# A change to a kernel

A Trainium2 kernel in Tile for eight cores. Each change is traced through the code before it is run; then its result is given, and at the end why.

## The inputs

From the reference program:

~~~python
D_MODEL = 1024
BATCH = 1
SEQ = 512
DEPTH = 1
GLA_HEADS = 4
GLA_DK = 128
GLA_DV = 256
GLA_RANK = 16
GLA_TAU = 16.0
GLA_CHUNK = 64
MOBA_HEADS = 8
MOBA_DH = 64
MOBA_BLOCK = 256
MOBA_TOPK = 3
MOBA_Q_CHUNK = 16
REL_BUCKETS = 32
REL_MAX_DIST = 128
D_FF = 2816
CONV_W = 3
EPS = 1e-6
N_BRANCHES = 2
NEG_INF = -1e30
GLA_QK_W = GLA_HEADS * GLA_DK
GLA_V_W = GLA_HEADS * GLA_DV
MOBA_W = MOBA_HEADS * MOBA_DH
IN_SPLITS = (GLA_QK_W, GLA_QK_W, GLA_V_W, GLA_V_W, GLA_RANK, MOBA_W, MOBA_W, MOBA_W, N_BRANCHES * D_MODEL)
D_IN = 2 * GLA_QK_W + 2 * GLA_V_W + GLA_RANK + 3 * MOBA_W + N_BRANCHES * D_MODEL
kernel_name = 'gla_moba_gated_hybrid'
_drawn_inputs = setup_float32
def setup_float32(seed: int = 0) -> dict:
    key = jax.random.key(0)
    ks = jax.random.split(key, 16)
    def nrm(k, shape, scale):
        return jax.random.normal(k, shape, jnp.float32) * scale
    return {
        'x': nrm(ks[0], (BATCH, SEQ, D_MODEL), 1.0),
        'rel_bias': nrm(ks[1], (REL_BUCKETS, MOBA_HEADS), 0.5),
        'norm_mix': 1.0 + nrm(ks[2], (DEPTH, D_MODEL), 0.05),
        'w_in': nrm(ks[3], (DEPTH, D_MODEL, D_IN), D_MODEL ** -0.5),
        'w_lr_up': nrm(ks[4], (DEPTH, GLA_RANK, GLA_QK_W), GLA_RANK ** -0.5),
        'b_forget': 1.0 + nrm(ks[5], (DEPTH, GLA_QK_W), 0.5),
        'gla_out_norm': 1.0 + nrm(ks[6], (DEPTH, GLA_V_W), 0.05),
        'w_branch_gla': nrm(ks[7], (DEPTH, GLA_V_W, D_MODEL), GLA_V_W ** -0.5),
        'w_branch_moba': nrm(ks[8], (DEPTH, MOBA_W, D_MODEL), MOBA_W ** -0.5),
        'w_out': nrm(ks[9], (DEPTH, D_MODEL, D_MODEL), D_MODEL ** -0.5),
        'norm_ffn': 1.0 + nrm(ks[10], (DEPTH, D_MODEL), 0.05),
        'w_up': nrm(ks[11], (DEPTH, D_MODEL, 2 * D_FF), D_MODEL ** -0.5),
        'conv_w': nrm(ks[12], (DEPTH, CONV_W, 2 * D_FF), CONV_W ** -0.5),
        'conv_b': nrm(ks[13], (DEPTH, 2 * D_FF), 0.02),
        'w_down': nrm(ks[14], (DEPTH, D_FF, D_MODEL), D_FF ** -0.5),
        'norm_final': 1.0 + nrm(ks[15], (D_MODEL,), 0.05),
    }
def setup_float32(seed=0):
    import zlib
    import numpy as np
    out = dict(_drawn_inputs(seed))
    spreads = {}
    factors = {'gla_out_norm': 3.16, 'conv_b': 4.025}
    for name, (base, spread) in spreads.items():
        noise = np.random.default_rng([zlib.crc32(name.encode()), seed]).standard_normal(out[name].shape)
        drawn = base * np.exp(spread * noise) if base else spread * noise
        out[name] = jnp.asarray(drawn.astype(out[name].dtype))
    for name, factor in factors.items():
        out[name] = (out[name] * factor).astype(out[name].dtype)
    return out
def setup_inputs():
    return {k: jnp.asarray(v).astype(jnp.bfloat16) for k, v in setup_float32(0).items()}
~~~

## The kernel

This version passes the check below. Lines that stand in the diff are not repeated here, as marked.

~~~python
import numpy as np
import ml_dtypes
import concourse.bass as bass
from concourse import mybir
BF = mybir.dt.bfloat16
F32 = mybir.dt.float32
ACT = mybir.ActivationFunctionType
OP = mybir.AluOpType
AX = mybir.AxisListType
CHIP = ("core_a", "core_b", "hbm")
GROUP = [list(range(8))]
D = 1024
T = 512
FF = 352
DFF = 2816
EPS = 1e-6
O_Q, O_K, O_V, O_R, O_A, O_QB, O_KB, O_VB, O_G = 0, 512, 1024, 2048, 3072, 3088, 3600, 4112, 4624
FCH = ((0, 128), (128, 128), (256, 96))
def input_shard_spec():
    return {
        "rel_bias": (None, CHIP),
# ... lines 22 to 27 stand in the diff
    nf = np.maximum(n, 1).astype(np.float32)
    large = 16 + (np.log(nf / np.float32(16)) / np.float32(np.log(8.0)) * 16).astype(np.int32)
    return np.where(n < 16, n, np.minimum(large, 31))
def _tables():
    p = np.arange(128)
# ... lines 33 to 40 stand in the diff
    b = _bucket(dist)
    for i in range(640):
        hot[b[i] if dist[i] >= 0 else 32, i] = 1.0
    return a.astype(ml_dtypes.bfloat16), hot.astype(ml_dtypes.bfloat16)
def kernel(tc, ins, outs):
    nc = tc.nc
    out = outs[0]
    x, w_in = ins["x"], ins["w_in"]
# ... lines 49 to 143 stand in the diff
        nc.vector.memset(onec[:], 1.0)
        ones256 = S([128, 128], BF, "ones256")
        nc.vector.memset(ones256[:], 1.0 / 256)
        ones1 = S([128, 128], BF, "ones1")
        nc.vector.memset(ones1[:], 1.0)
# ... lines 149 to 206 stand in the diff
        nc.scalar.activation(z1[:], z1[:], ACT.Ln, bias=onec[:])
        z4 = S([128, T], F32, "z4")
        nc.vector.tensor_scalar(out=z4[:], in0=pz[:], scalar1=bfg, scalar2=0.0, op0=OP.add, op1=OP.min)
        nc.vector.tensor_tensor(out=z4[:], in0=z4[:], in1=z1[:], op=OP.subtract)
# ... lines 211 to 235 stand in the diff
                    nc.tensor.matmul(p[:, tt, :], hT[:, k, t * 128:(t + 1) * 128], wV[:, k, :], start=(k == 0), stop=(k == 7))
# ... lines 237 to 258 stand in the diff
                inc = cc.remote_dma_broadcast_einops(dst, src, remote_sem=cc.sems[i], repeat=pat)
                cc.wait_inc(cc.sems[i], inc, acquire=[dst])
            nmx = S([128, 4], F32, "nmx")
            sm = S([128, 4], F32, "sm")
            rsm = S([128, 4], F32, "rsm")
            P = [S([128, 128 * (i + 1)], BF, f"P{i}") for i in range(4)]
# ... lines 265 to 300 stand in the diff
                    nc.tensor.matmul(pU[par][:, t, :], ket[b:b + 64, t, :], vv[b:b + 64, t, 0:128], start=True, stop=True,
                                     tile_position=(b, 0))
            St = S([128, 8, 128], BF, "St", tag="wQ")
            nc.vector.tensor_copy(out=St[:, 1, :], in_=pU[0][:, 0, :])
# ... lines 305 to 311 stand in the diff
                    c = 2 * t + par
# ... lines 313 to 343 stand in the diff
            rms = S([128, 4, 64], F32, "rms")
            nc.scalar.activation(rms[:], pms[:], ACT.Ln, bias=eps[:])
# ... lines 346 to 447 stand in the diff
~~~

## The check

Each version is built for the chip and then run in the instruction-level simulator with its race detector on. The run must end, and the outputs must be finite and agree with the reference within bounds. A version can fail by a data race, a semaphore race, a deadlock, NaN or inf, wrong values, a read of memory that it has not written, or a refusal by the build. The simulator fills memory that was never written with NaN and refuses most reads of bytes that still belong to an earlier tile. Tile gives a tile its slot at its first write; tiles of one tag take their slots in the order in which the code first writes them, while other ready work may be reordered; a deadlock over slots is found when the kernel is built.

## Change 1, to the kernel above

~~~diff
--- before.py
+++ after.py
@@ -22,6 +22,8 @@
         "w_lr_up": (None, None, ("core_a", "core_b")),
         "b_forget": (None, ("core_a", "core_b")),
         "gla_out_norm": (None, CHIP),
+        "norm_final": ("hbm",),
+        "w_down": (None, None, "hbm"),
     }
 def _bucket(d):
     n = np.maximum(d, 0)
@@ -33,8 +35,7 @@
     ident = np.eye(128, dtype=np.float32)
     anti = ident[::-1].copy()
     mask = ((p[:, None] <= p[None, :]) & (p[:, None] // 64 == p[None, :] // 64)).astype(np.float32)
-    pair = (p[:, None] % 64 == p[None, :] % 64).astype(np.float32)
-    a = np.concatenate([ident, anti, mask, pair], axis=1)
+    a = np.concatenate([ident, anti, mask], axis=1)
     hot = np.zeros((33, 640), np.float32)
     u = np.arange(640)
     dist = 511 - u
@@ -49,95 +50,98 @@
     ca, chot = _tables()
     t_a = nc.inline_tensor(ca, name="cst_a")
     t_h = nc.inline_tensor(chot, name="cst_hot")
+    SYNC = mybir.DependencyInfo(mybir.DependencyClass.Sync, mybir.DependencyReason.DATA)
+    NOSYNC = mybir.DependencyInfo(mybir.DependencyClass.NoSync, mybir.DependencyReason.DATA)
+    def after(i, j, info=None):
+        tc.add_manual_dep(i.ins, j.ins.name, info or SYNC, reason="order")
     with (
         tc.sbuf_pool(name="sb", bufs=1) as sb,
-        tc.psum_pool(name="ps", bufs=8) as pp,
+        tc.psum_pool(name="pg", bufs=4) as pg,
+        tc.psum_pool(name="pm", bufs=4) as pm,
         tc.tile_pool(name="dr", bufs=1, space=bass.MemoryType.DRAM) as dr,
     ):
-        def ps(shape, dt=F32):
-            return pp.tile(shape, dt, name="ps")
+        def G(shape, dt=F32):
+            return pg.tile(shape, dt, name="g")
+        def M(shape, dt=F32):
+            return pm.tile(shape, dt, name="m")
         def S(shape, dt, name, tag=None):
             return sb.tile(shape, dt, name=name, tag=tag or name)
-        nc.scalar.preload_act_table_set("natural_log_exp_and_others")
+        hot = S([33, 640], BF, "hot")
+        nc.scalar.dma_start(out=hot[:], in_=t_h[:, :])
+        relb = S([33, 1], BF, "relb")
+        nc.vector.memset(relb[:], -1e30)
+        nc.scalar.dma_start(out=relb[0:32, :], in_=ins["rel_bias"][:, :])
         xt = S([128, 4, D], BF, "xt")
         for t in range(4):
             nc.sync.dma_start(out=xt[:, t, :], in_=x[0, t * 128:(t + 1) * 128, :])
-        cst = S([128, 4, 128], BF, "cst")
-        nc.gpsimd.dma_start(out=cst[:], in_=t_a[:, :].rearrange("p (a b) -> p a b", a=4))
-        ident, anti, mask, pair = (cst[:, i, :] for i in range(4))
+        cst = S([128, 3, 128], BF, "cst")
+        nc.scalar.dma_start(out=cst[:], in_=t_a[:, :].rearrange("p (a b) -> p a b", a=3))
+        ident, anti, mask = (cst[:, i, :] for i in range(3))
         vr = S([18, 128], BF, "vr")
-        nc.gpsimd.dma_start(out=vr[0:8, :], in_=ins["norm_mix"][0].rearrange("(a b) -> a b", b=128))
+        nc.scalar.dma_start(out=vr[0:8, :], in_=ins["norm_mix"][0].rearrange("(a b) -> a b", b=128))
+        nc.scalar.preload_act_table_set("natural_log_exp_and_others")
         nc.gpsimd.dma_start(out=vr[8:16, :], in_=ins["norm_ffn"][0].rearrange("(a b) -> a b", b=128))
         nc.gpsimd.dma_start(out=vr[16:17, :], in_=ins["b_forget"][:, :])
         nc.gpsimd.dma_start(out=vr[17:18, :], in_=ins["gla_out_norm"][:, :])
-        hot = S([33, 640], BF, "hot")
-        nc.gpsimd.dma_start(out=hot[:], in_=t_h[:, :])
-        relb = S([33, 1], BF, "relb")
-        nc.vector.memset(relb[:], -1e30)
-        nc.gpsimd.dma_start(out=relb[0:32, :], in_=ins["rel_bias"][:, :])
         wlr = S([80, 128], BF, "wlr")
         nc.gpsimd.dma_start(out=wlr[64:80, :], in_=ins["w_lr_up"][0])
         pid = nc.sync.partition_id()
         half = nc.sync.snap(pid // 2)
+        ppid = nc.gpsimd.partition_id()
+        pgrp = nc.gpsimd.snap(ppid // 2 * 2)
+        phh = nc.gpsimd.snap(ppid % 2)
         wv = w_in[0].rearrange("(k p) n -> p k n", p=128)
-        def wload(name, parts):
-            n = sum(w for _, w in parts)
-            t = S([128, 8, n], BF, name)
-            o = 0
-            for off, w in parts:
-                nc.sync.dma_start(out=t[:, :, o:o + w], in_=wv[:, :, off])
-                o += w
-            return t
         wA = S([128, 8, 80], BF, "wA")
         nc.sync.dma_start(out=wA[:, :, 64:80], in_=wv[:, :, O_A:O_A + 16])
         nc.sync.dma_start(out=wA[:, :, 0:64], in_=wv[:, :, bass.ds(pid * 64 + O_QB, 64)])
+        chain = []
         def wslice(name, off, w):
             t = S([128, 8, w], BF, name)
-            nc.sync.dma_start(out=t[:], in_=wv[:, :, bass.ds(off, w)])
+            chain.append(nc.sync.dma_start(out=t[:], in_=wv[:, :, bass.ds(off, w)]))
             return t
         wK = wslice("wK", half * 128 + O_K, 128)
+        wKB = wslice("wKB", pid * 64 + O_KB, 64)
         wQ = wslice("wQ", half * 128 + O_Q, 128)
-        wKB = wslice("wKB", pid * 64 + O_KB, 64)
         wV = S([128, 8, 192], BF, "wV")
         nc.sync.dma_start(out=wV[:, :, 0:128], in_=wv[:, :, bass.ds(pid * 128 + O_V, 128)])
         nc.sync.dma_start(out=wV[:, :, 128:192], in_=wv[:, :, bass.ds(pid * 64 + O_VB, 64)])
         wR = wslice("wR", pid * 128 + O_R, 128)
-        wGA = wslice("wGA", pid * 128 + O_G, 128)
-        wGB = wslice("wGB", pid * 128 + O_G + D, 128)
         xo = S([64, D], BF, "xo")
-        nc.sync.dma_start(out=xo[:], in_=x[0, bass.ds(pid * 64, 64), :])
+        wG = wslice("wG", pid * 256 + O_G, 256)
+        chain.append(nc.sync.dma_start(out=xo[:], in_=x[0, bass.ds(pid * 64, 64), :]))
+        def bulk(dst, src):
+            i = nc.sync.dma_start(out=dst, in_=src)
+            after(i, chain[-3])
+            chain.append(i)
         Wb = S([64, 8, D], BF, "Wb")
-        nc.sync.dma_start(out=Wb[:], in_=ins["w_branch_moba"][0].rearrange("(r p) n -> p r n", p=64))
+        vb = ins["w_branch_moba"][0].rearrange("(r p) n -> p r n", p=64)
+        for i in range(2):
+            bulk(Wb[:, 4 * i:4 * i + 4, :], vb[:, 4 * i:4 * i + 4, :])
         Wa = S([128, 8, D], BF, "Wa")
         Wo = S([128, 8, D], BF, "Wo")
         for t, src in ((Wa, "w_branch_gla"), (Wo, "w_out")):
             v = ins[src][0].rearrange("(k p) n -> p k n", p=128)
             for i in range(4):
-                nc.sync.dma_start(out=t[:, 2 * i:2 * i + 2, :], in_=v[:, 2 * i:2 * i + 2, :])
-        Wu = S([128, 8, 2 * FF], BF, "Wu")
-        vu = ins["w_up"][0].rearrange("(k p) n -> p k n", p=128)
-        for i in range(2):
-            for ab in range(2):
-                nc.sync.dma_start(
-                    out=Wu[:, 4 * i:4 * i + 4, ab * FF:(ab + 1) * FF],
-                    in_=vu[:, 4 * i:4 * i + 4, bass.ds(pid * FF + ab * DFF, FF)])
+                bulk(t[:, 2 * i:2 * i + 2, :], v[:, 2 * i:2 * i + 2, :])
         cw = S([8, FF], BF, "cw")
         for ab in range(2):
             nc.sync.dma_start(out=cw[ab * 4:ab * 4 + 3, :], in_=ins["conv_w"][0, :, bass.ds(pid * FF + ab * DFF, FF)])
             nc.sync.dma_start(out=cw[ab * 4 + 3:ab * 4 + 4, :], in_=ins["conv_b"][:, bass.ds(pid * FF + ab * DFF, FF)])
         gfin = S([128, 512], BF, "gfin")
-        for h in range(2):
-            nc.gpsimd.dma_start(out=gfin[h * 64:(h + 1) * 64, :],
-                                in_=ins["norm_final"][h * 512:(h + 1) * 512].unsqueeze(0).broadcast_to([64, 512]))
+        nc.sync.dma_start(out=gfin[:], in_=ins["norm_final"][:].unsqueeze(0).broadcast_to([128, 512]))
+        Wu = S([128, 8, 2 * FF], BF, "Wu")
+        vu = ins["w_up"][0].rearrange("(k p) n -> p k n", p=128)
+        for i in range(2):
+            for ab in range(2):
+                bulk(Wu[:, 4 * i:4 * i + 4, ab * FF:(ab + 1) * FF],
+                     vu[:, 4 * i:4 * i + 4, bass.ds(pid * FF + ab * DFF, FF)])
+        Wd = S([128, 3, 8, 512], BF, "Wd")
         vd = ins["w_down"][0].rearrange("(r f) n -> f r n", f=FF)
-        Wd = []
-        def load_wd(j):
-            f0, m = FCH[j]
-            Wd.append(S([128, 8, D], BF, f"Wd{j}", tag=("Wd0", "Wd1", "Wa")[j]))
-            for i in range(4):
-                nc.sync.dma_start(out=Wd[j][0:m, 2 * i:2 * i + 2, :], in_=vd[f0:f0 + m, 2 * i:2 * i + 2, :])
-        load_wd(0)
-        load_wd(1)
+        for j, (f0, m) in enumerate(FCH):
+            for i in range(2):
+                bulk(Wd[0:m, j, 4 * i:4 * i + 4, :], vd[f0:f0 + m, 4 * i:4 * i + 4, :])
+        zt = S([128, 512], BF, "zt")
+        nc.vector.memset(zt[:], 0.0)
         eps = S([128, 1], F32, "eps")
         nc.vector.memset(eps[:], EPS)
         onec = S([128, 1], F32, "onec")
@@ -149,58 +153,67 @@
         smask = S([128, 8, 64], F32, "smask")
         nc.gpsimd.memset(smask[:], 1.0)
         nc.gpsimd.memset(smask[:, :, 0:1], 0.0)
-        pv = ps([128, 18], BF)
-        nc.tensor.transpose(pv[:], vr[:], ident[0:18, 0:18])
-        vec = S([128, 18], F32, "vec")
-        nc.vector.tensor_copy(out=vec[:], in_=pv[:])
-        gmix, gffn, bfg, gno = vec[:, 0:8], vec[:, 8:16], vec[:, 16:17], vec[:, 17:18]
+        def warm(pool, n, dep=None):
+            w = pool([128, 512])
+            for q in range(n):
+                i = nc.tensor.matmul(w[:], zt[:, 0:128], zt[:], start=True, stop=True)
+                if dep is not None and q == 0:
+                    after(i, dep, NOSYNC)
+        warm(M, 12)
         bvec = S([1, 640], BF, "bvec")
         for o, w in ((0, 512), (512, 128)):
-            pb = ps([1, w])
+            pb = G([1, w])
             nc.tensor.matmul(pb[:], relb[:], hot[:, o:o + w], start=True, stop=True)
-            nc.scalar.copy(out=bvec[:, o:o + w], in_=pb[:])
+            nc.vector.tensor_copy(out=bvec[:, o:o + w], in_=pb[:])
         bd = dr.tile([1, 640], BF, name="bd")
         nc.gpsimd.dma_start(out=bd[:], in_=bvec[:])
         Bt = S([128, 512], BF, "Bt")
         bap = bd[:]
         nc.gpsimd.dma_start(out=Bt[:], in_=bass.AP(bap.tensor, bap.offset, [[1, 128], [1, 512]]))
-        ss = S([128, 4], F32, "ss")
+        warm(M, 12)
+        pv = G([128, 18], BF)
+        nc.tensor.transpose(pv[:], vr[:], ident[0:18, 0:18])
+        vec = S([128, 18], F32, "vec")
+        nc.vector.tensor_copy(out=vec[:], in_=pv[:])
+        gmix, gffn, bfg, gno = vec[:, 0:8], vec[:, 8:16], vec[:, 16:17], vec[:, 17:18]
+        ss = S([128, 8], F32, "ss")
         rs = S([128, 4], F32, "rs")
-        hn = xt
         junkv = S([128, D], BF, "junkv")
         junk = S([128, D], BF, "junk")
         hT = S([128, 8, T], BF, "hT")
-        pt = [ps([128, 2, T], BF) for _ in range(4)]
+        pt = [M([128, 2, T], BF) for _ in range(4)]
         for t in range(4):
-            if t % 2 == 0:
-                nc.scalar.activation(junk[:], xt[:, t, :], ACT.Square, accum_out=ss[:, t:t + 1])
-            else:
-                nc.vector.scalar_tensor_tensor(out=junkv[:], in0=xt[:, t, :], scalar=1.0, in1=xt[:, t, :],
-                                               op0=OP.mult, op1=OP.mult, accum_out=ss[:, t:t + 1])
-            nc.scalar.activation(rs[:, t:t + 1], ss[:, t:t + 1], ACT.Ln, bias=eps[:], scale=1.0 / D)
+            c = 1024 if t < 2 else 512
+            nc.scalar.activation(junk[:, 0:c], xt[:, t, 0:c], ACT.Square, accum_out=ss[:, 2 * t:2 * t + 1])
+            tot = ss[:, 2 * t:2 * t + 1]
+            if c < D:
+                nc.vector.scalar_tensor_tensor(out=junkv[:, c:D], in0=xt[:, t, c:D], scalar=1.0, in1=xt[:, t, c:D],
+                                               op0=OP.mult, op1=OP.mult, accum_out=ss[:, 2 * t + 1:2 * t + 2])
+                nc.vector.tensor_tensor(out=tot, in0=tot, in1=ss[:, 2 * t + 1:2 * t + 2], op=OP.add)
+            nc.scalar.activation(rs[:, t:t + 1], tot, ACT.Ln, bias=eps[:], scale=1.0 / D)
             nc.scalar.activation(rs[:, t:t + 1], rs[:, t:t + 1], ACT.Exp, scale=-0.5)
-            nc.vector.tensor_scalar(out=hn[:, t, :], in0=xt[:, t, :], scalar1=rs[:, t:t + 1], scalar2=None, op0=OP.mult)
+            nc.vector.tensor_scalar(out=xt[:, t, :], in0=xt[:, t, :], scalar1=rs[:, t:t + 1], scalar2=None, op0=OP.mult)
             for k in range(8):
-                nc.tensor.transpose(pt[k // 2][:, k % 2, t * 128:(t + 1) * 128], hn[:, t, k * 128:(k + 1) * 128], ident)
+                nc.tensor.transpose(pt[k // 2][:, k % 2, t * 128:(t + 1) * 128], xt[:, t, k * 128:(k + 1) * 128], ident)
         for k in range(8):
             if k % 2 == 0:
                 nc.vector.tensor_scalar(out=hT[:, k, :], in0=pt[k // 2][:, k % 2, :], scalar1=gmix[:, k:k + 1],
                                         scalar2=None, op0=OP.mult)
             else:
                 nc.scalar.activation(hT[:, k, :], pt[k // 2][:, k % 2, :], ACT.Copy, scale=gmix[:, k:k + 1])
-        def proj(w, m):
-            p = ps([128, T])
+        def proj(pool, *wm):
+            ps = [pool([128, T]) for _ in wm]
             for k in range(8):
-                nc.tensor.matmul(p[0:m, :], w[:, k, 0:m], hT[:, k, :], start=(k == 0), stop=(k == 7))
-            return p
-        pA = proj(wA, 80)
+                for p, (w, m) in zip(ps, wm):
+                    nc.tensor.matmul(p[0:m, :], w[:, k, 0:m], hT[:, k, :], start=(k == 0), stop=(k == 7))
+            return ps
+        pA, pK = proj(G, (wA, 80), (wK, 128))
         alr = S([80, T], BF, "alr")
         nc.scalar.copy(out=alr[64:80, :], in_=pA[64:80, :])
+        pz = G([128, T])
+        nc.tensor.matmul(pz[:], wlr[64:80, :], alr[64:80, :], start=True, stop=True, tile_position=(64, 0))
         qb = S([64, T], BF, "qb")
         nc.vector.tensor_scalar(out=qb[:], in0=pA[0:64, :], scalar1=0.125, scalar2=None, op0=OP.mult)
-        pK = proj(wK, 128)
-        pz = ps([128, T])
-        nc.tensor.matmul(pz[:], wlr[64:80, :], alr[64:80, :], start=True, stop=True, tile_position=(64, 0))
         z1 = S([128, T], F32, "z1")
         nc.scalar.activation(z1[:], pz[:], ACT.Abs, bias=bfg)
         nc.scalar.activation(z1[:], z1[:], ACT.Exp, scale=-1.0)
@@ -211,25 +224,25 @@
         cb = S([128, T], F32, "cb")
         nc.vector.tensor_tensor_scan(out=cb[:], data0=smask[:].rearrange("p a b -> p (a b)"), data1=z4[:],
                                      initial=0.0, op0=OP.mult, op1=OP.add)
+        (pKB,) = proj(M, (wKB, 64))
+        kb = S([64, T], BF, "kb")
+        nc.vector.tensor_copy(out=kb[:], in_=pKB[0:64, :])
+        (pQ,) = proj(G, (wQ, 128))
+        enb = S([128, T], F32, "enb")
+        nc.scalar.activation(enb[:], cb[:], ACT.Exp, scale=-1.0 / 16)
         eb = S([128, T], F32, "eb")
         nc.scalar.activation(eb[:], cb[:], ACT.Exp, scale=1.0 / 16)
-        enb = S([128, T], F32, "enb")
-        nc.scalar.activation(enb[:], cb[:], ACT.Exp, scale=-1.0 / 16)
         eb3 = eb[:].rearrange("p (c i) -> p c i", i=64)
         kd = S([128, T], BF, "kd")
         nc.vector.tensor_tensor(out=kd[:], in0=pK[:], in1=enb[:], op=OP.mult)
         ke = S([128, 8, 64], BF, "ke")
         nc.vector.tensor_tensor(out=ke[:], in0=kd[:].rearrange("p (c i) -> p c i", i=64),
                                 in1=eb3[:, :, 63:64].broadcast_to([128, 8, 64]), op=OP.mult)
-        pQ = proj(wQ, 128)
         qd = S([128, T], BF, "qd")
         nc.vector.scalar_tensor_tensor(out=qd[:], in0=pQ[:], scalar=128.0 ** -0.5, in1=eb[:], op0=OP.mult, op1=OP.mult)
-        pKB = proj(wKB, 64)
-        kb = S([64, T], BF, "kb")
-        nc.scalar.copy(out=kb[:], in_=pKB[0:64, :])
         vv = S([128, 4, 192], BF, "vv")
         for t2 in range(2):
-            p = ps([128, 2, 192])
+            p = M([128, 2, 192])
             for tt in range(2):
                 t = t2 * 2 + tt
                 for k in range(8):
@@ -237,22 +250,25 @@
             nc.scalar.copy(out=vv[:, t2 * 2:t2 * 2 + 2, :], in_=p[:])
         x1s = S([64, 8, 64], BF, "x1s")
         x1r = S([64, 8, 64], BF, "x1r")
-        x2s = S([128, 8, 3, 64], BF, "x2s")
-        x2r = S([128, 8, 3, 64], BF, "x2r")
+        xrs = S([128, 8, 64], BF, "xrs")
+        xrr = S([128, 8, 64], BF, "xrr")
+        xgs = S([128, 8, 2, 64], BF, "xgs")
+        xgr = S([128, 8, 2, 64], BF, "xgr")
         x3s = S([128, 8, 64], BF, "x3s")
         x3r = S([128, 8, 64], BF, "x3r")
-        hs = S([128, 8, 64], BF, "hs")
-        hr = S([128, 8, 8, 64], BF, "hr")
-        g1s = S([128, 8, 2, 64], BF, "g1s", tag="wK")
-        g1r = S([128, 8, 2, 64], BF, "g1r")
-        g2s = S([96, 8, 64], BF, "g2s")
-        g2r = S([96, 8, 64], BF, "g2r")
-        ys = S([128, 512], BF, "ys")
-        yr = xt[:].rearrange("p t (a f) -> p (t a) f", f=512)
-        A2A = "R p S f -> S p R f"
-        with tc.collective(replica_groups=GROUP, sems=7,
-                           shared_outs=[x1r[:], x2r[:], x3r[:], hr[:], g1r[:], g2r[:], yr]) as cc:
-            def a2a(i, dst, src, pat=A2A):
+        x2b = S([128, 8, 64], BF, "x2b")
+        hr = S([128, 2, 8, 4, 64], BF, "hr")
+        r2s = S([128, 64], BF, "r2s")
+        rr2 = S([128, 8, 64], BF, "rr2")
+        g1s = S([128, 8, 2, 128], BF, "g1s", tag="wG")
+        g1r = S([128, 8, 2, 128], BF, "g1r")
+        g2s = S([96, 8, 128], BF, "g2s", tag="wK")
+        g2r = S([96, 8, 128], BF, "g2r")
+        ys = S([128, 514], BF, "ys")
+        yr = S([128, 8, 514], BF, "yr")
+        with tc.collective(replica_groups=GROUP, sems=10,
+                           shared_outs=[x1r[:], xrr[:], xgr[:], x3r[:], hr[:], rr2[:], g1r[:], g2r[:], yr[:]]) as cc:
+            def a2a(i, dst, src, pat="R p S f -> S p R f"):
                 inc = cc.remote_dma_broadcast_einops(dst, src, remote_sem=cc.sems[i], rearrange=pat)
                 cc.wait_inc(cc.sems[i], inc, acquire=[dst])
             def ag(i, dst, src, pat):
@@ -265,36 +281,25 @@
             PT = [S([128, 128 * (i + 1)], BF, f"PT{i}") for i in range(4)]
             for i in range(4):
                 n = 128 * (i + 1)
-                pS = ps([128, T])
+                pS = M([128, T])
                 nc.tensor.matmul(pS[:, 0:n], qb[:, i * 128:(i + 1) * 128], kb[:, 0:n], start=True, stop=False)
                 nc.tensor.matmul(pS[:, 0:n], anti, Bt[:, 512 - n:512], start=False, stop=True)
                 nc.vector.tensor_reduce(out=nmx[:, i:i + 1], in_=pS[:, 0:n], axis=AX.X, op=OP.max, negate=True)
                 nc.scalar.activation(P[i][:], pS[:, 0:n], ACT.Exp, bias=nmx[:, i:i + 1], accum_out=sm[:, i:i + 1])
                 nc.vector.reciprocal(out=rsm[:, i:i + 1], in_=sm[:, i:i + 1])
                 nc.vector.tensor_scalar(out=P[i][:], in0=P[i][:], scalar1=rsm[:, i:i + 1], scalar2=None, op0=OP.mult)
-            pO = ps([128, T])
-            for i in range(4):
-                pT = ps([128, T], BF)
-                for kc in range(i + 1):
-                    nc.tensor.transpose(pT[:, kc * 128:(kc + 1) * 128], P[i][:, kc * 128:(kc + 1) * 128], ident)
-                nc.vector.tensor_copy(out=PT[i][:], in_=pT[:, 0:128 * (i + 1)])
-                for kc in range(i + 1):
-                    nc.tensor.matmul(pO[0:64, i * 128:(i + 1) * 128], vv[:, kc, 128:192], PT[i][:, kc * 128:(kc + 1) * 128],
-                                     start=(kc == 0), stop=(kc == i))
-            nc.scalar.copy(out=x1s[:], in_=pO[0:64, :].rearrange("p (s f) -> p s f", f=64))
-            a2a(0, x1r[:], x1s[:])
-            pk = ps([128, 4, 128], BF)
+            pk = G([128, 4, 128], BF)
             for t in range(4):
                 nc.tensor.transpose(pk[:, t, :], ke[:].rearrange("p c i -> p (c i)")[:, t * 128:(t + 1) * 128], ident)
             ket = S([128, 4, 128], BF, "ket")
             nc.scalar.copy(out=ket[:], in_=pk[:])
-            pat = ps([128, 4, 128])
+            pat = G([128, 4, 128])
             for t in range(4):
                 nc.tensor.matmul(pat[:, t, :], kd[:, t * 128:(t + 1) * 128], qd[:, t * 128:(t + 1) * 128], start=True, stop=True)
             at = S([128, 4, 128], BF, "at")
             nc.vector.scalar_tensor_tensor(out=at[:], in0=pat[:], scalar=3e38, in1=mask.unsqueeze(1).broadcast_to([128, 4, 128]),
                                            op0=OP.min, op1=OP.mult)
-            pU = [ps([128, 4, 128]) for _ in range(2)]
+            pU = [G([128, 4, 128]) for _ in range(2)]
             for t in range(4):
                 for par in range(2):
                     b = par * 64
@@ -305,7 +310,7 @@
             for c in range(1, 7):
                 nc.vector.scalar_tensor_tensor(out=St[:, c + 1, :], in0=St[:, c, :], scalar=eb[:, c * 64 + 63:c * 64 + 64],
                                                in1=pU[c % 2][:, c // 2, :], op0=OP.mult, op1=OP.add)
-            pOa = ps([128, T])
+            pOa = G([128, T])
             for t in range(4):
                 nc.tensor.matmul(pOa[:, t * 128:(t + 1) * 128], vv[:, t, 0:128], at[:, t, :], start=True, stop=False)
                 for par in range(2):
@@ -313,31 +318,51 @@
                     if c:
                         nc.tensor.matmul(pOa[:, c * 64:(c + 1) * 64], St[:, c, :], qd[:, c * 64:(c + 1) * 64],
                                          start=False, stop=(par == 1))
-            pR = proj(wR, 128)
+            pO = M([128, T])
+            for i in range(4):
+                pT = M([128, T], BF)
+                for kc in range(i + 1):
+                    nc.tensor.transpose(pT[:, kc * 128:(kc + 1) * 128], P[i][:, kc * 128:(kc + 1) * 128], ident)
+                nc.scalar.copy(out=PT[i][:], in_=pT[:, 0:128 * (i + 1)])
+                for kc in range(i + 1):
+                    nc.tensor.matmul(pO[0:64, i * 128:(i + 1) * 128], vv[:, kc, 128:192], PT[i][:, kc * 128:(kc + 1) * 128],
+                                     start=(kc == 0), stop=(kc == i))
+            exl = nc.scalar.copy(out=x1s[:], in_=pO[0:64, :].rearrange("p (s f) -> p s f", f=64))
+            a2a(0, x1r[:], x1s[:])
+            (pR,) = proj(M, (wR, 128))
             rr = S([128, T], BF, "rr")
-            nc.scalar.activation(rr[:], pR[:], ACT.Silu)
-            nc.vector.tensor_scalar(out=x2s[:, :, 0, :], in0=rr[:].rearrange("p (s f) -> p s f", f=64), scalar1=gno,
+            si = nc.scalar.activation(rr[:], pR[:], ACT.Silu)
+            after(si, exl, NOSYNC)
+            nc.vector.tensor_scalar(out=xrs[:], in0=rr[:].rearrange("p (s f) -> p s f", f=64), scalar1=gno,
                                     scalar2=None, op0=OP.mult)
-            for j, w in ((1, wGA), (2, wGB)):
-                pG = proj(w, 128)
-                nc.scalar.activation(x2s[:, :, j, :], pG[:].rearrange("p (s f) -> p s f", f=64), ACT.Tanh, scale=0.5)
-            a2a(1, x2r[:], x2s[:], "R p S j f -> S p R j f")
+            a2a(1, xrr[:], xrs[:])
             nc.vector.tensor_copy(out=x3s[:], in_=pOa[:].rearrange("p (s f) -> p s f", f=64))
             a2a(2, x3r[:], x3s[:])
-            pxo = ps([128, 8, 64], BF)
-            for k in range(8):
-                nc.tensor.transpose(pxo[:, k, :], xo[:, k * 128:(k + 1) * 128], ident[0:64, 0:64])
-            xoT = S([128, 8, 64], F32, "xoT", tag="wR")
-            nc.vector.tensor_copy(out=xoT[:], in_=pxo[:])
-            pB = ps([128, 8, 64])
+            for j in range(2):
+                pG = M([128, T])
+                for k in range(8):
+                    nc.tensor.matmul(pG[:], wG[:, k, j * 128:(j + 1) * 128], hT[:, k, :], start=(k == 0), stop=(k == 7))
+                th = nc.scalar.activation(xgs[:, :, j, :], pG[:].rearrange("p (s f) -> p s f", f=64), ACT.Tanh, scale=0.5)
+            a2a(3, xgr[:], xgs[:], "R p S j f -> S p R j f")
+            gts = xgr[:].rearrange("p r j f -> p (r j) f")
+            gh = S([128, 16, 64], BF, "gh", tag="wR")
+            nc.vector.tensor_scalar(out=gh[:], in0=gts, scalar1=0.5, scalar2=0.5, op0=OP.mult, op1=OP.add)
+            pB = G([128, 8, 64])
             for m in range(8):
                 for r in range(8):
                     nc.tensor.matmul(pB[:, m, :], Wb[:, r, m * 128:(m + 1) * 128], x1r[:, r, :], start=(r == 0), stop=(r == 7))
             tB = S([128, 8, 64], BF, "tB")
-            nc.vector.scalar_tensor_tensor(out=tB[:], in0=x2r[:, :, 2, :], scalar=1.0, in1=pB[:], op0=OP.add, op1=OP.mult)
-            osq = S([128, 8, 64], BF, "osq")
+            nc.vector.tensor_tensor(out=tB[:], in0=gh[:, 8:16, :], in1=pB[:], op=OP.mult)
+            pX = G([128, 8, 64])
+            nc.tensor.matmul(pX[:], zt[:, 0:128], zt[:], start=True, stop=False)
+            for m in range(8):
+                nc.tensor.matmul(pX[:, m, :], xo[:, m * 128:(m + 1) * 128], ident[0:64, 0:64], start=False, stop=False)
+                for k in range(8):
+                    nc.tensor.matmul(pX[:, m, :], Wo[:, k, m * 128:(m + 1) * 128], tB[:, k, :], start=False, stop=False)
+            tl = nc.scalar.preload_act_table_set("natural_log_exp_and_others")
+            osq = S([128, 8, 64], BF, "osq", tag="P3")
             nc.scalar.activation(osq[:], x3r[:], ACT.Square)
-            pms = ps([128, 4, 64])
+            pms = G([128, 4, 64])
             o4 = osq[:].rearrange("p (h two) f -> p h two f", two=2)
             nc.tensor.matmul(pms[:], ones256[:], o4[:, :, 0, :], start=True, stop=False)
             nc.tensor.matmul(pms[:], ones256[:], o4[:, :, 1, :], start=False, stop=True)
@@ -346,102 +371,126 @@
             rmb = S([128, 4, 64], BF, "rmb")
             nc.scalar.activation(rmb[:], rms[:], ACT.Exp, scale=-0.5)
             orr = S([128, 8, 64], BF, "orr")
-            nc.vector.tensor_tensor(out=orr[:], in0=x3r[:], in1=x2r[:, :, 0, :], op=OP.mult)
+            nc.vector.tensor_tensor(out=orr[:], in0=x3r[:], in1=xrr[:], op=OP.mult)
             oa = S([128, 8, 64], BF, "oa")
             for par in range(2):
                 nc.vector.tensor_tensor(out=oa[:].rearrange("p (h two) f -> p h two f", two=2)[:, :, par, :],
                                         in0=orr[:].rearrange("p (h two) f -> p h two f", two=2)[:, :, par, :],
                                         in1=rmb[:], op=OP.mult)
-            pAo = ps([128, 8, 64])
-            for m in range(8):
-                for r in range(8):
-                    nc.tensor.matmul(pAo[:, m, :], Wa[:, r, m * 128:(m + 1) * 128], oa[:, r, :], start=(r == 0), stop=(r == 7))
+            pAo = [G([128, 4, 64]) for _ in range(2)]
             tA = S([128, 8, 64], BF, "tA")
-            nc.vector.scalar_tensor_tensor(out=tA[:], in0=x2r[:, :, 1, :], scalar=1.0, in1=pAo[:], op0=OP.add, op1=OP.mult)
-            mx = S([128, 8, 64], BF, "mx")
-            nc.vector.tensor_tensor(out=mx[:], in0=tA[:], in1=tB[:], op=OP.add)
-            load_wd(2)
-            pX = ps([128, 8, 64])
-            for m in range(8):
-                for k in range(8):
-                    nc.tensor.matmul(pX[:, m, :], Wo[:, k, m * 128:(m + 1) * 128], mx[:, k, :], start=(k == 0), stop=(k == 7))
-            x2 = S([128, 8, 64], F32, "x2", tag="z1")
-            nc.vector.scalar_tensor_tensor(out=x2[:], in0=pX[:], scalar=0.5, in1=xoT[:], op0=OP.mult, op1=OP.add)
+            for hh in range(2):
+                for m in range(4):
+                    for r in range(8):
+                        nc.tensor.matmul(pAo[hh][:, m, :], Wa[:, r, (4 * hh + m) * 128:(4 * hh + m + 1) * 128], oa[:, r, :],
+                                         start=(r == 0), stop=(r == 7))
+                nc.vector.tensor_tensor(out=tA[:, 4 * hh:4 * hh + 4, :], in0=gh[:, 4 * hh:4 * hh + 4, :], in1=pAo[hh][:], op=OP.mult)
+            for kh in range(2):
+                for m in range(8):
+                    for k in range(4 * kh, 4 * kh + 4):
+                        lm = nc.tensor.matmul(pX[:, m, :], Wo[:, k, m * 128:(m + 1) * 128], tA[:, k, :], start=False,
+                                              stop=(m == 7 and k == 7))
             xsq = S([128, 8, 64], BF, "xsq")
-            nc.scalar.activation(xsq[:], x2[:], ACT.Square)
-            pm2 = ps([128, 64])
+            for hh in range(2):
+                sl = slice(4 * hh, 4 * hh + 4)
+                nc.vector.tensor_copy(out=x2b[:, sl, :], in_=pX[:, sl, :])
+                nc.scalar.activation(xsq[:, sl, :], pX[:, sl, :], ACT.Square)
+                ag(4 + hh, hr[:, hh], x2b[:, sl, :], "R p k f -> S p R k f")
+            pm2 = G([128, 64])
             for k in range(8):
                 nc.tensor.matmul(pm2[:], ones1[:], xsq[:, k, :], start=(k == 0), stop=(k == 7))
             r2 = S([128, 64], F32, "r2")
             nc.scalar.activation(r2[:], pm2[:], ACT.Ln, bias=eps[:], scale=1.0 / D)
-            r2e = S([128, 64], F32, "r2e")
-            nc.scalar.activation(r2e[:], r2[:], ACT.Exp, scale=-0.5)
-            xg = S([128, 8, 64], F32, "xg", tag="z4")
-            nc.vector.tensor_tensor(out=xg[:], in0=x2[:], in1=gffn.unsqueeze(2).broadcast_to([128, 8, 64]), op=OP.mult)
-            nc.vector.tensor_tensor(out=hs[:], in0=xg[:], in1=r2e[:].unsqueeze(1).broadcast_to([128, 8, 64]), op=OP.mult)
-            ag(3, hr[:], hs[:], "R p k f -> S p R k f")
-            pcv = ps([128, 3, 8], BF)
+            nc.scalar.activation(r2s[:], r2[:], ACT.Exp, scale=-0.5)
+            ag(6, rr2[:], r2s[:], "R p f -> S p R f")
+            rrf = rr2[:].rearrange("p r f -> p (r f)")
+            nc.scalar.preload_act_table_set("silu_and_others")
+            pcv = G([128, 3, 8], BF)
             for j, (f0, m) in enumerate(FCH):
                 nc.tensor.transpose(pcv[0:m, j, :], cw[:, f0:f0 + m], ident[0:8, 0:8])
             cv = S([128, 3, 8], F32, "cv")
             nc.vector.tensor_copy(out=cv[:, 0:2, :], in_=pcv[:, 0:2, :])
             nc.vector.tensor_copy(out=cv[0:96, 2, :], in_=pcv[0:96, 2, :])
+            for k in range(8):
+                nc.vector.tensor_scalar(out=Wu[:, k, :], in0=Wu[:, k, :], scalar1=gffn[:, k:k + 1], scalar2=None, op0=OP.mult)
+            warm(M, 16, lm)
+            hq = S([128, 8, 512], BF, "hq", tag="hT")
+            hk = [hr[:, k // 4, :, k % 4, :] for k in range(8)]
+            x2p = S([128, 4, 2, 64], BF, "x2p", tag="kb")
             for j, (f0, m) in enumerate(FCH):
+                ps = [M([128, T]) for _ in range(2)]
+                if j == 0:
+                    for k in range(8):
+                        for ab in range(2):
+                            nc.tensor.matmul(ps[ab][0:m, :], Wu[:, k, ab * FF + f0:ab * FF + f0 + m], hk[k],
+                                             start=(k == 0), stop=(k == 7))
+                    for k in range(8):
+                        nc.vector.tensor_tensor(out=hq[:, k, :].rearrange("p (r f) -> p r f", f=64), in0=hk[k], in1=rr2[:], op=OP.mult)
+                    nc.gpsimd.tensor_copy(out=x2p[:].rearrange("p q r f -> p r q f"),
+                                          in_=hr[:, bass.ds(phh, 1), bass.ds(pgrp, 2), :, :].rearrange("p a r q f -> p (a r) q f"))
+                else:
+                    for ab in range(2):
+                        for k in range(8):
+                            nc.tensor.matmul(ps[ab][0:m, :], Wu[:, k, ab * FF + f0:ab * FF + f0 + m], hq[:, k, :],
+                                             start=(k == 0), stop=(k == 7))
                 res = []
                 for ab in range(2):
-                    p = ps([128, T])
-                    for k in range(8):
-                        nc.tensor.matmul(p[0:m, :], Wu[:, k, ab * FF + f0:ab * FF + f0 + m], hr[:, :, k, :],
-                                         start=(k == 0), stop=(k == 7))
+                    p = ps[ab]
                     u = S([128, T], F32, f"u{j}{ab}", tag=("junk", "junkv", "smask")[(2 * j + ab) % 3])
                     ub = S([128, T], BF, f"ub{j}{ab}", tag=f"ub{j % 2}{ab}")
                     c = [cv[0:m, j, ab * 4 + i:ab * 4 + i + 1] for i in range(4)]
+                    if j == 0:
+                        p = S([128, T], F32, f"v{ab}", tag=("z1", "z4")[ab])
+                        nc.vector.tensor_tensor(out=p[0:m, :], in0=ps[ab][0:m, :], in1=rrf[0:m, :], op=OP.mult)
                     nc.scalar.activation(u[0:m, :], p[0:m, :], ACT.Identity, bias=c[3], scale=c[2])
-                    nc.vector.scalar_tensor_tensor(out=u[0:m, 1:T], in0=p[0:m, 0:T - 1], scalar=c[1], in1=u[0:m, 1:T],
-                                                   op0=OP.mult, op1=OP.add)
-                    nc.vector.tensor_copy(out=ub[0:m, 0:2], in_=u[0:m, 0:2])
+                    if j < 2 and ab == 1:
+                        v1 = S([128, T], F32, f"v1{j}", tag=("cb", "enb")[j])
+                        nc.scalar.activation(v1[0:m, 0:T - 1], p[0:m, 0:T - 1], ACT.Copy, scale=c[1])
+                        nc.gpsimd.tensor_tensor(out=u[0:m, 1:T], in0=v1[0:m, 0:T - 1], in1=u[0:m, 1:T], op=OP.add)
+                    else:
+                        nc.vector.scalar_tensor_tensor(out=u[0:m, 1:T], in0=p[0:m, 0:T - 1], scalar=c[1], in1=u[0:m, 1:T],
+                                                       op0=OP.mult, op1=OP.add)
+                    nc.gpsimd.tensor_copy(out=ub[0:m, 0:2], in_=u[0:m, 0:2])
                     nc.vector.scalar_tensor_tensor(out=ub[0:m, 2:T], in0=p[0:m, 0:T - 2], scalar=c[0], in1=u[0:m, 2:T],
                                                    op0=OP.mult, op1=OP.add)
                     res.append(ub)
-                sg = S([128, T], BF, f"sg{j}")
+                sg = S([128, T], BF, f"sg{j}", tag=f"sg{j % 2}")
                 nc.scalar.activation(sg[0:m, :], res[0][0:m, :], ACT.Silu)
                 dst = g1s[:, :, j, :] if j < 2 else g2s[:]
-                nc.vector.tensor_tensor(out=dst, in0=sg[0:m, :].rearrange("p (s f) -> p s f", f=64),
-                                        in1=res[1][0:m, :].rearrange("p (s f) -> p s f", f=64), op=OP.mult)
+                dst = dst.rearrange("p (g h) f -> p g h f", h=2)
+                nc.vector.tensor_tensor(
+                    out=dst,
+                    in0=sg[0:m, :].rearrange("p (s f) -> p s f", f=128).unsqueeze(2).broadcast_to([m, 4, 2, 128]),
+                    in1=res[1][0:m, :].rearrange("p (s f) -> p s f", f=128).unsqueeze(2).broadcast_to([m, 4, 2, 128]), op=OP.mult)
                 if j == 1:
-                    a2a(4, g1r[:], g1s[:], "R p S j f -> S p R j f")
-            a2a(5, g2r[:], g2s[:])
-            px2 = ps([128, 512])
-            identf = S([128, 128], F32, "identf")
-            nc.vector.tensor_copy(out=identf[:], in_=ident)
-            for h in range(2):
-                for q in range(4):
-                    nc.tensor.transpose(px2[h * 64:(h + 1) * 64, q * 128:(q + 1) * 128], x2[:, h * 4 + q, :], identf[:])
-            x2t = S([128, 512], F32, "x2t", tag="cb")
-            nc.vector.tensor_copy(out=x2t[:], in_=px2[:])
-            pY = ps([128, 512])
-            steps = [(j, r) for j in range(3) for r in range(8)]
-            for n, (j, r) in enumerate(steps):
+                    a2a(7, g1r[:], g1s[:], "R p S j f -> S p R j f")
+            a2a(8, g2r[:], g2s[:])
+            pY = G([128, 512])
+            for n, (j, r) in enumerate([(j, r) for j in range(3) for r in range(8)]):
                 m = FCH[j][1]
                 lhs = g1r[:, r, j, :] if j < 2 else g2r[:, r, :]
-                for h in range(2):
-                    nc.tensor.matmul(pY[h * 64:(h + 1) * 64, :], lhs, Wd[j][0:m, r, h * 512:(h + 1) * 512],
-                                     start=(n == 0), stop=(n == 23))
-            y = S([128, 512], F32, "y", tag="enb")
-            nc.vector.tensor_tensor(out=y[:], in0=pY[:], in1=x2t[:], op=OP.add)
-            ysq = S([128, 512], BF, "ysq")
-            yss = S([128, 1], F32, "yss")
-            nc.scalar.activation(ysq[:], y[:], ACT.Square, accum_out=yss[:])
-            pairf = S([128, 128], F32, "pairf")
-            nc.vector.tensor_copy(out=pairf[:], in_=pair)
-            pf = ps([128, 1])
-            nc.tensor.matmul(pf[:], pairf[:], yss[:], start=True, stop=True)
-            rf = S([128, 1], F32, "rf")
-            nc.scalar.activation(rf[:], pf[:], ACT.Ln, bias=eps[:], scale=1.0 / D)
-            rfe = S([128, 1], F32, "rfe")
-            nc.scalar.activation(rfe[:], rf[:], ACT.Exp, scale=-0.5)
-            nc.vector.scalar_tensor_tensor(out=ys[:], in0=y[:], scalar=rfe[:], in1=gfin[:], op0=OP.mult, op1=OP.mult)
-            ag(6, yr, ys[:], "R p f -> S p R f")
-        ov = out[0].rearrange("(r t) (h f) -> h t r f", t=64, h=2)
-        nc.sync.dma_start(out=ov[0], in_=yr[0:64])
-        nc.scalar.dma_start(out=ov[1], in_=yr[64:128])
+                nc.tensor.matmul(pY[:], lhs, Wd[0:m, j, r, :], start=(n == 0), stop=(n == 23))
+                if n == 0:
+                    for q in range(4):
+                        nc.tensor.matmul(pY[:, q * 128:(q + 1) * 128], x2p[:, q].rearrange("p r f -> p (r f)"), ident,
+                                         start=False, stop=False)
+            ysq = S([128, 512], BF, "ysq", tag="xsq")
+            yf = ys[:, 512:514].bitcast(F32)
+            nc.scalar.activation(ysq[:], pY[:], ACT.Square, accum_out=yf)
+            nc.vector.tensor_tensor(out=ys[:, 0:512], in0=pY[:], in1=gfin[:], op=OP.mult)
+            nc.scalar.preload_act_table_set("natural_log_exp_and_others")
+            ag(9, yr[:], ys[:], "R p f -> S p R f")
+        rf = S([128, 4], F32, "rf")
+        ya = yr[:].bitcast(F32)[:, :, 256:257].rearrange("p (g h) o -> p g (h o)", h=2)
+        nc.vector.tensor_tensor(out=rf[:].unsqueeze(2), in0=ya[:, :, 0:1], in1=ya[:, :, 1:2], op=OP.add)
+        nc.scalar.activation(rf[:], rf[:], ACT.Ln, bias=eps[:], scale=1.0 / D)
+        nc.scalar.activation(rf[:], rf[:], ACT.Exp, scale=-0.5)
+        ot = S([128, 4, D], BF, "ot", tag="xt")
+        for g in range(4):
+            src = yr[:, 2 * g:2 * g + 2, 0:512]
+            dst = ot[:, g, :].rearrange("p (h f) -> p h f", h=2)
+            if g == 1:
+                nc.scalar.activation(dst, src, ACT.Copy, scale=rf[:, g:g + 1])
+            else:
+                nc.vector.tensor_scalar(out=dst, in0=src, scalar1=rf[:, g:g + 1], scalar2=None, op0=OP.mult)
+            (nc.sync, nc.scalar)[g % 2].dma_start(out=out[0, g * 128:(g + 1) * 128, :], in_=ot[:, g, :])
~~~

### Trace

1. Hunks in order.
- Input spec: `norm_final` and `w_down` are split over `"hbm"`.
- `_tables`: the `pair` block is dropped, so `a` is 384 wide.
- Set-up: pools `pg` and `pm` with 4 banks each, `after`, small loads moved to the scalar queue, `wG` of 256 columns, chained `bulk` loads, `Wd` as one `[128, 3, 8, 512]` tile, and `zt`.
- Norm phase: `warm`, `ss` of 8 columns, and `proj` over several outputs.
- Collective: 10 semaphores, new buffers `xrr`, `xgr`, `rr2`, wider `g1r`/`g2r`, and `yr` of 514 columns.
- Attention reordered.
- `pX` is seeded by zeros and collects residual and both branches.
- FFN: j=0 runs on raw `hr`, later j on `hq`.
- Tail: 128 tokens × 512 columns per core, with the norm after the gather.

2. Constants. `cst` is `[128, 3, 128]` and the rearrange uses `a=3`, so 384 columns match. `pair`, `pairf` and `identf` have no remaining printed reader.

3. Gate shards. `wG` starts at `pid * 256 + O_G`. Core 0 holds columns 0..255, core 3 768..1023, core 7 1792..2047. With `"p r j f -> p (r j) f"` the block index is 2r+j, so 0..7 are the GLA gate and 8..15 the MoBA gate. `gh[:, 8:16, :]` multiplies `pB` and `gh[:, 4*hh:...]` multiplies `pAo`. The 0.5·tanh+0.5 form replaces the later factor 0.5, so the arithmetic agrees.

4. Does `pX` keep its sums while groups interleave? The `zt` matmul with `start=True` writes all 512 columns on 128 partitions, which sets every written-bit. Each later write, `xo`, `Wo`·`tB`, `Wo`·`tA`, has `start=False` and adds. By the Trainium skill's page on PSUM a second `first_mm` in that bank would clear the bits; none is issued, because `pms` and `pAo` are other tiles in other banks. `stop` comes at m=7, k=7 only. `xo` is 64 partitions and `ident[0:64, 0:64]` matches, giving the transposed 64 tokens.

5. PSUM slots of `g`, in first-write order: pb, pb, pv, pA, pK, pz, pQ, pk, pat, pU0, pU1, pOa, pB, pX, pms, pAo0, pAo1, pm2, pcv, pY. With pA, pK, pz and pQ live, pk waits for `alr` and `qb`, which need nothing later. pat takes pz's, which ends before `kd`. The pU pair likely takes the slots of pK and pQ; `qd` needs only `eb`. pOa takes pk's after `ket`. At pAo1 the live ones are pX, pAo0 and pAo1, since pB ended with `tB`, pOa with `x3s` and pms with `rms`. No cycle appears.

6. Slots of `m`: the warm tiles end with their last matmul. The four `pt` live together to the `hT` writes, exactly four banks. pKB, two `p`, and four `pS` follow. In the output loop pT0 is written first and pO second, and pO stays while pT1..pT3 rotate through three. The FFN uses pairs: j=0 two, j=1 two, j=2 waits for j=0's readers. The j=0 readers wait on `rr2`, whose producer `pm2` is in the other pool and does not wait on the FFN. Closed.

7. Could the manual edges make a loop? Before the first `bulk`, `chain` holds wK, wKB, wQ, wR, wG and xo, six entries, so `chain[-3]` exists and is wR. Each edge goes to an earlier DMA. The Silu edge goes to `exl`, earlier on ScalarE; the warm edge to `lm`, earlier on TensorE. None points forward.

8. Reused tags. `gh` on `wR` is 2048 bytes against 2048. `g1s` on `wG` is 4096 against 4096; `g2s` on `wK` 2048. `hq` on `hT` 8192; `x2p` on `kb` 1024; `osq` on `P3` 1024; `v0`, `v1` on z1, z4 and `v10`, `v11` on cb, enb 2048. `ot` on `xt` 8192. Each old tile's last reader stands earlier in the code: `hT` ends with pG, `kb` with pS, `cb` with the two Exp, `enb` with `kd`.

9. SBUF in bytes per partition.
- Inputs and weights through `Wd`, including `wA` 1280, the three 16384 branch weights, `Wu` 11264 and `Wd` 24576: 115168.
- Constants, `junk`, `hT` and projections to `vv`: 151488.
- Exchange buffers through `yr` (8224) : 187520.
- `nmx` group 96, P and PT 5120, `ket` and `at` 2048, `rr` and `tB` 2048: 196832.
- rms, rmb, orr, oa, tA, xsq 5632; r2 and cv 352; ub 4096; sg 2048; rf 32: 208992.

The Trainium skill's SBUF page leaves about 208 KiB, so about 3,800 bytes remain. The same sum for the earlier version gives about 210400, so the total shrinks.

10. FFN arrival order. `ag(4)` and `ag(5)` fill `hr[:, 0]` and `hr[:, 1]`, layout [p, half, R, q, f]. `hk[k]` is channel block k for all tokens, 8×64 = 512 columns. For j=0 the scale is applied per token by `rrf` before the convolution, so shifts by one and two use normalised values. For j=1, 2 `hq` carries it. `gffn` is folded into `Wu` by row block k, which matches the contraction dimension.

11. Does GpSimd touch PSUM? Its add reads `v1` and `u`, both `S` tiles; its copies read `u` and `hr`. At j=1, ScalarE reads PSUM `p` into `v1`. Columns 0:2 of `ub` come from `u`, and 2:T from VectorE, covering all 512. For ab=1 and j < 2 GpSimd adds the c[1] term instead of VectorE.

12. Token and column ownership. `dst` becomes [m, 4, 2, 128]: receiver 2g+h gets tokens g·128..g·128+127 for both h. Core 5 gets group 2, and its half is 1. The axis order in `CHIP` ends in `hbm`, consistent with `phh = ppid % 2`, and `Wd` and `gfin` are that 512-column half. `x2p` for core 5 reads half 1, R 4..5, q 0..3; for core 7 R 6..7, inside eight. The identity matmul puts [token, channel] into `pY`.

13. `pY`: n=0 starts with 128 rows and all 512 columns, then four residual matmuls with `start=False`, then n=1..23. n=16..23 uses 96 rows of `g2r` and of `Wd`, which the load wrote with `0:m`. Unloaded rows 96..127 at j=2 are never read.

14. Tail. `ys[:, 512:514]` starts at byte 1024, aligned for fp32. ScalarE writes it and VectorE writes 0:512; both read `pY`, and the bank tracker orders them. In `yr` viewed as fp32 a row is 257 words and word 256 is the sum. `ya` pairs cores 2g and 2g+1, whose halves add to 1024 columns, hence `1.0 / D`. Output g takes both halves in order.

15. Exchanges: indices 0..9 are each used once against `sems=10`, so no wait shares a semaphore. Each destination is in `shared_outs`. `yr` no longer aliases `xt`, and `ot` is local.

16. Weighing. No fault was found. The residual risks are the set name `"silu_and_others"`, for which the Trainium skill gives no entry, and the register-offset GpSimd read of `hr`. The riskiest new access is that read; it is closed by `ppid // 2 * 2` with length 2 and `ppid % 2` with length 1, after both gathers' `acquire=[dst]`. The forecast is that the version passes.

Verdict before the run: it passes the check (chance of passing: 84 in 100).

### Result

The version produced NaN or inf.

~~~text
concourse.bass_interp.WorkerFailure: Worker process crashed during simulation: 2 (exit code 1), 5 (exit code 1)
Worker 2 raised bass_rust.NonfiniteError: ys_418 has 3 nan elements, 0.004559824902723736%
(The other workers' errors are in this exception's `raised`, and on stderr.)
~~~

## Trying a fix

Worker 2's message names `ys_418` with 3 NaN elements, 0.00456 percent; 3 divided by that share is 65792, or 128 × 514, the whole `ys` tile counted as bf16. Worker 5 shows only its exit code. The change made `yf = ys[:, 512:514].bitcast(F32)` and let ScalarE accumulate an fp32 sum there. That sum is finite, but its low 16 bits, taken alone as bf16 column 512, are arbitrary mantissa bits. A low half with its bits 7 to 14 all set and a nonzero remainder reads as a NaN, 254 of 65536 patterns. `ag(9, yr[:], ys[:], ...)` reads all 514 columns as bf16. Three such sums fit the count; NaN rows do not. Both columns must hold finite bf16 values that still carry the sum. A rounded part plus its remainder do so without any retyped send.

~~~diff
--- before.py
+++ after.py
@@ -476,11 +476,15 @@
                                          start=False, stop=False)
             ysq = S([128, 512], BF, "ysq", tag="xsq")
-            yf = ys[:, 512:514].bitcast(F32)
-            nc.scalar.activation(ysq[:], pY[:], ACT.Square, accum_out=yf)
+            yss = S([128, 1], F32, "yss", tag="rsm")
+            nc.scalar.activation(ysq[:], pY[:], ACT.Square, accum_out=yss[:])
+            nc.vector.tensor_copy(out=ys[:, 512:513], in_=yss[:])
+            nc.vector.tensor_tensor(out=ys[:, 513:514], in0=yss[:], in1=ys[:, 512:513], op=OP.subtract)
             nc.vector.tensor_tensor(out=ys[:, 0:512], in0=pY[:], in1=gfin[:], op=OP.mult)
             nc.scalar.preload_act_table_set("natural_log_exp_and_others")
             ag(9, yr[:], ys[:], "R p f -> S p R f")
         rf = S([128, 4], F32, "rf")
-        ya = yr[:].bitcast(F32)[:, :, 256:257].rearrange("p (g h) o -> p g (h o)", h=2)
+        y2s = S([128, 8], F32, "y2s", tag="r2")
+        nc.vector.tensor_tensor(out=y2s[:].unsqueeze(2), in0=yr[:, :, 512:513], in1=yr[:, :, 513:514], op=OP.add)
+        ya = y2s[:].rearrange("p (g h) -> p g h", h=2)
         nc.vector.tensor_tensor(out=rf[:].unsqueeze(2), in0=ya[:, :, 0:1], in1=ya[:, :, 1:2], op=OP.add)
         nc.scalar.activation(rf[:], rf[:], ACT.Ln, bias=eps[:], scale=1.0 / D)
~~~

Columns 512 and 513 now hold a rounded sum and its remainder, both finite bf16, so no half of an fp32 word is read alone. Adding them after the gather restores about 16 significant bits, ample for the norm. `yss` and `y2s` fit the finished slots of `rsm` and `r2`, so no space is added, and the 514-column exchange is unchanged. The remaining risk is a value fault in the tail or in another exchange that the stop hid. Chance of passing: 85 in 100.

The patched version passed the check.

The pass supports the arbitrary low half as the source; it was not run on a chip. "NaN rows do not" goes too far: two NaN columns plus their NaN sum also make 3. Columns 0 to 511 are computed as before, so the pass excludes that. "Both columns must hold finite bf16 values" is one choice: a separate F32 tile would serve. The patch only quiets the check and gives up the exact float32 sum.

## Why change 1 failed

The rule, borne out by the message and the pass: the finite check read these bytes as bfloat16, although a float32 view wrote them. The run does not tell whether the check goes by the declared dtype of `ys` or by the view `ys[:]` that the send reads, since both are bfloat16 over 514 columns. Before the change the sum lay in its own F32 tile `yss`, and `ys` had 512 columns of bfloat16 results.

On a chip only the checker objects: the gather has the same dtype on both sides, the DMA copies bytes, and `yr[:].bitcast(F32)` reads the float32 back (not run).

The trace in hindsight. Step 14 is incomplete rather than false in what it counts. It checked that byte 1024 is aligned and that word 256 of a row of `yr` is the sum, and stopped there. It assumed that a bitcast is harmless if address and index agree. It never asked what the other reading of those bytes gives, although the check lists "NaN or inf" among the faults. The printed code was enough for the doubt: `ys = S([128, 514], BF, "ys")` declares bfloat16, and ScalarE writes 128 float32 sums per core. If their low halves are spread evenly, about four NaN patterns are expected over 8 × 128 sums, so a NaN on some core was likely.

Step 16 therefore ranked the wrong access as the riskiest. The GpSimd read of `hr` and the name `"silu_and_others"` both stand in the patched version, which passes. Steps 5, 7 and 15 hold on their counts: the `g` slot order, the six entries in `chain`, and indices 0 to 9.

To carry over. When a change packs float32 values into columns of a bfloat16 tile by a bitcast, read the low halves as bfloat16 and count the NaN patterns, because this simulator can check those bytes as bfloat16 and stop on a NaN that no computed value holds.
